# A change to a kernel

A Trainium2 kernel in raw Bass. Each change is traced through the code before it is run; then its result is given, and at the end why.

## The inputs

From the reference program:

~~~python
D_MODEL = 1024
BATCH = 1
SEQ = 1024
DEPTH = 1
DEC_BATCH = 8
DEC_SEQ = 4
PAST_LEN = 512
PAGE_SIZE = 128
H_M = 4
DK_M = 128
DV_M = 128
W_M = H_M * DV_M
H_F = 8
DH_F = 64
W_F = H_F * DH_F
D_FF = -(-8 * D_MODEL // (3 * 256)) * 256
PLE_DIM = 256
CHUNK = 128
Q_BLOCK = 128
EPS = 1e-6
F_SCALE = DH_F ** -0.5
K_SCALE_M = DK_M ** -0.5
SPLIT_SIZES = (W_M, W_M, W_M, W_M, H_M, H_M, W_F, W_F, W_F, H_F, D_MODEL, D_MODEL)
D_IN = sum(SPLIT_SIZES)
kernel_name = 'mlstm_fox_gated_hybrid_step'
_drawn_inputs = setup_inputs
def setup_inputs(seed: int = 0) -> dict:
    key = jax.random.key(seed)
    ks = iter(jax.random.split(key, 48))
    f32 = jnp.float32
    def nrm(shape, scale):
        return jax.random.normal(next(ks), shape, f32) * scale
    n_pages = PAST_LEN // PAGE_SIZE
    n_used = DEC_BATCH * n_pages
    n_pool = n_used + n_used // 4
    page_table = jax.random.permutation(next(ks), n_pool)[:n_used].reshape(DEC_BATCH, n_pages).astype(jnp.int32)
    return {
        'x_prompt': nrm((BATCH, SEQ, D_MODEL), 1.0),
        'x_sample': nrm((DEC_BATCH, DEC_SEQ, D_MODEL), 1.0),
        'p_prompt': nrm((DEPTH, BATCH, SEQ, PLE_DIM), 1.0),
        'p_sample': nrm((DEPTH, DEC_BATCH, DEC_SEQ, PLE_DIM), 1.0),
        'cache_k': nrm((DEPTH, n_pool, PAGE_SIZE, H_F, DH_F), 1.0),
        'cache_v': nrm((DEPTH, n_pool, PAGE_SIZE, H_F, DH_F), 1.0),
        'cache_logf': jax.nn.log_sigmoid(2.5 + nrm((DEPTH, n_pool, PAGE_SIZE, H_F), 1.0)),
        'state_C': nrm((DEPTH, DEC_BATCH, H_M, DK_M, DV_M), 0.1),
        'state_n': nrm((DEPTH, DEC_BATCH, H_M, DK_M), 0.1),
        'state_m': nrm((DEPTH, DEC_BATCH, H_M), 1.0),
        'page_table': page_table,
        'g_mix': 1.0 + nrm((DEPTH, D_MODEL), 0.02),
        'w_in': nrm((DEPTH, D_MODEL, D_IN), D_MODEL ** -0.5),
        'b_mi': nrm((DEPTH, H_M), 0.1),
        'b_mf': jnp.linspace(3.0, 6.0, H_M, dtype=f32)[None, :] + nrm((DEPTH, H_M), 0.1),
        'b_ff': jnp.linspace(1.0, 4.0, H_F, dtype=f32)[None, :] + nrm((DEPTH, H_F), 0.1),
        'g_mh': 1.0 + nrm((DEPTH, H_M, DV_M), 0.02),
        'g_qn': 1.0 + nrm((DEPTH, DH_F), 0.02),
        'g_kn': 1.0 + nrm((DEPTH, DH_F), 0.02),
        'w_pa': nrm((DEPTH, W_M, D_MODEL), W_M ** -0.5),
        'w_pb': nrm((DEPTH, W_F, D_MODEL), W_F ** -0.5),
        'w_out': nrm((DEPTH, D_MODEL, D_MODEL), D_MODEL ** -0.5),
        'g_ffn': 1.0 + nrm((DEPTH, D_MODEL), 0.02),
        'w_gu': nrm((DEPTH, D_MODEL, 2 * D_FF), D_MODEL ** -0.5),
        'w_down': nrm((DEPTH, D_FF, D_MODEL), D_FF ** -0.5),
        'g_ple': 1.0 + nrm((DEPTH, D_MODEL), 0.02),
        'w_ple_gate': nrm((DEPTH, D_MODEL, D_MODEL), D_MODEL ** -0.5),
        'w_ple_proj': nrm((DEPTH, PLE_DIM, D_MODEL), PLE_DIM ** -0.5),
    }
def setup_inputs(seed=0):
    import zlib
    import numpy as np
    out = dict(_drawn_inputs(seed))
    spreads = {}
    factors = {'g_mh': 8.0, 'g_qn': 8.0, 'g_kn': 2.798, 'g_ffn': 4.319, 'g_ple': 8.0}
    for name, (base, spread) in spreads.items():
        noise = np.random.default_rng([zlib.crc32(name.encode()), seed]).standard_normal(out[name].shape)
        drawn = base * np.exp(spread * noise) if base else spread * noise
        out[name] = jnp.asarray(drawn.astype(out[name].dtype))
    for name, factor in factors.items():
        out[name] = (out[name] * factor).astype(out[name].dtype)
    return out
~~~

## The kernel

This version passes the check below. Parts that the changes do not touch are left out, as marked.

~~~python
from contextlib import ExitStack
import concourse.bass as bass
from concourse import mybir
F32 = mybir.dt.float32
F32R = mybir.dt.float32r
BF16 = mybir.dt.bfloat16
I32 = mybir.dt.int32
ALU = mybir.AluOpType
ACT = mybir.ActivationFunctionType
AX = mybir.AxisListType
P = 128
D = 1024
KC = D // P
SEQ = 1024
DB, DS = 8, 4
NS = DB * DS
T = SEQ + NS
NT = 3
TW = T // NT
HT = T // 4
HM, DM = 4, 128
HF, DH = 8, 64
W = 512
NCH = SEQ // P
PAGES, PAGE = 4, 128
# ... lines 26 to 31 left out
GB = 4
# ... lines 33 to 35 left out
def program(nc, a, o):
    ctx = ExitStack()
    with ctx:
        def at(name, kb, shape, dt=F32):
            return nc.alloc_sbuf_tensor_at(name, shape, dt, offset=BASE + kb)
# ... lines 41 to 45 left out
        ROOM = 212800
        b01 = [ctx.enter_context(nc.psum_tensor(f"bank{i}", [P, 512], F32)) for i in range(2)]
        PAIR = [ctx.enter_context(nc.psum_tensor(f"pair{i}", [P, 1024], F32)) for i in range(3)]
        BANK = b01 + [PAIR[i][:, j * 512:(j + 1) * 512] for i in range(3) for j in range(2)]
# ... lines 50 to 176 left out
        XR = at("XR", ROOM - KC * T * 4, [P, KC, T])
# ... lines 178 to 198 left out
        raw, wha, wla, gs, after = [], [], [], [], []
# ... lines 200 to 206 left out
        t_base = top[0]
# ... lines 208 to 216 left out
        hst5 = at("hst5", t_base + (KC + HM) * T * 4, [P, HM, T])
# ... lines 218 to 221 left out
        rv = [at("rv0", rv_at, [P, TW]), at("rv1", rv_at + TW * 4, [P, TW]), take("rv2", [P, TW])]
        assert top[0] <= attn_consts_end, top[0]
        sqt = tmp
        rvB = at("rvB", attn_consts, [P, T])
        FSZ = 4 * HT * 2 * 4
        xfh, xfl = [], []
# ... lines 228 to 230 left out
        wfh = take("wfh", [P, 7, 4 * P], F32R)
        wfl = take("wfl", [P, 7, 4 * P], F32R)
# ... lines 233 to 235 left out
        t1_at = t_base - 2 * KC * P * 4 * 2 - 256 - 2 * FSZ
        assert s_end <= t1_at
        for f, where in enumerate((t_base, t_base + 2 * FSZ, t_base + 4 * FSZ, t_base + 6 * FSZ, t1_at, late, late + 2 * FSZ)):
            xfh.append(at(f"xfh{f}", where, [P, 4, 2 * HT], F32R))
            xfl.append(at(f"xfl{f}", where + FSZ, [P, 4, 2 * HT], F32R))
        t3x_at = t1_at + 2 * FSZ
        t3x = at("t3x", t3x_at, [P, 4, 2 * HT])
# ... lines 243 to 248 stand in the diff
        pTl = take("pTl", [P, 2, T], F32R)
        pjh = take("pjh", [P, 2, D], F32R)
# ... lines 251 to 256 left out
        s1 = at("s1", rv_at, [P, 2, HT])
        top[0] = attn_consts
        v6 = take("v6", [P, 2, HT])
        v7 = take("v7", [P, 2, HT])
        assert top[0] <= attn_consts_end
        top[0] = ROOM - KC * T * 4
        sg1 = take("sg1", [P, 2, HT])
        up1 = take("up1", [P, 2, HT])
        up2 = take("up2", [P, 2, HT])
        sg2 = take("sg2", [P, 2, HT])
        hst = [take(f"hst{j}", [P, 2, 2 * HT]) for j in range(2)]
        assert top[0] <= ROOM - KC * T * 2
        pjs = at("pjs", wf_end, [P, 3, TW])
        wdr, wdh, wdl, hbr, hbh, hbl = [], [], [], [], [], []
        for j, (where, h_where) in enumerate(((t3x_at, wf_end), (t1_at, t1_at + 3 * D * 4), (late, late + 3 * D * 4))):
            wdr.append(at(f"wdr{j}", where, [P, D]))
            wdh.append(at(f"wdh{j}", where + D * 4, [P, D], F32R))
# ... lines 274 to 298 left out
        def lg_bank(i):
            at = i % 2 * 512 if i < 4 else 0
            return pA[:, at:at + (i + 1) * P]
        def tp_bank(i):
            at = i % 2 * 512 if i < 4 else 0
# ... lines 304 to 381 left out
        qs_done = sem("qs_done")
# ... lines 383 to 386 left out
        u_mm = sem("u_mm")
# ... lines 388 to 468 left out
        rv_done = again("rv_done")
# ... lines 470 to 478 left out
        pj_outa = again("pj_outa")
        pj_st = [again(f"pj_st{i}") for i in range(3)]
        ra_ld = [again("ra_ld0"), again("ra_ld1")]
        ws_done = again("ws_done")
        wf_hi = again("wf_hi")
        wf_lo = again("wf_lo")
        xnorm = again("xnorm")
        t3_done = again("t3_done")
        t1_done = again("t1_done")
        t2_done = again("t2_done")
        t4_done = again("t4_done")
        xf_hi = again("xf_hi")
        xf_lo = [again(f"xf_lo{i}") for i in range(7)]
        p_mm = again("p_mm")
        s1_done = again("s1_done")
        ev_done = again("ev_done")
        g1_done = again("g1_done")
        sl2_done = again("sl2_done")
        h1_done = again("h1_done")
        h2_done = again("h2_done")
        hf_st = [again("hf_st0"), again("hf_st1")]
# ... lines 500 to 525 left out
        XTILES = NCH + 1
# ... lines 527 to 540 left out
        TAIL = (2, 2)
        IN3 = sum(sum(x) for x in FILL) + sum(TAIL)
# ... lines 543 to 568 stand in the diff
            if n % NFF == NFF - 1:
                eng.wait_ge(dn_mm, KC * (n // NFF + 1))
            else:
                eng.wait_ge(kd_mm, n + 1 - n // NFF)
        def bank_down(c):
            return BANK[(c + 6) % 8][:, 0:TW]
        def bank_gate(v):
            return BANK[(6, 7, 0, 1)[v % 4]][:, 0:TW]
        def bank_proj(u):
# ... lines 578 to 592 stand in the diff
            return range(FIRST + halves_before(g, i) // 6, FIRST + (halves_before(g, i) + FILL[g][i]) // 6)
        FILL_END = FIRST + halves_before(HF - 1, NCH) // 6, FIRST + IN3 // 6
        block = ctx.enter_context(nc.Block())
        @block.sync
        def _(sp):
# ... lines 598 to 606 left out
            def store_unit(u):
                i = u % XTILES
                rows = trows(i)
                sp.wait_ge(unit_out, u + 1)
                sp.dma_start(plane(u // XTILES)[i * P:i * P + rows, :], stage[0:rows, u % 3]).then_inc(unit_st[u % 3], 16)
# ... lines 612 to 690 left out
            def load_qk(g):
                if g:
                    sp.wait_ge(qk_lo, 2 * g)
                rows = slice(g * DH, (g + 1) * DH)
# ... lines 695 to 708 left out
            def load_pages(g, first, last):
                for n in range(first, last):
                    at_p = g * GB * PAGES + n
# ... lines 712 to 783 left out
            for c in range(2, KC):
# ... lines 785 to 791 left out
                if c >= 4:
                    k = 2 * (c - 4)
                    sp.dma_start(XR[:, k:k + 2, :], a["xT"].rearrange("(k p) t -> p k t", p=P)[:, k:k + 2, :]).then_inc(xr_in, 16)
# ... lines 795 to 804 left out
            def store_x(c):
                sp.wait_ge(x5_done, 3 * c + 6)
                sp.dma_start(o["xS"][c * P:(c + 1) * P, :], XR[:, c, :]).then_inc(xs_st, 16)
            def load_hidden(n):
                for j in range(2):
                    cols = slice(j * FF + n * P, j * FF + (n + 1) * P)
                    sp.dma_start(rawG[:] if n == 0 and j == 0 else rawA[n % 2][:, j], chunked("w_gu")[:, :, cols]).then_inc(ra_ld[n % 2], 16)
            def store_hidden(n):
                sp.wait_ge(h1_done, 2 * n + 2)
# ... lines 814 to 820 stand in the diff
                    sp.wait_ge(a_mm, 36)
                    sp.dma_start(pin[:], a["pT"].rearrange("(k p) t -> p k t", p=P)).then_inc(p_in, 16)
                    sp.dma_start(pjr[:], chunked("w_ple_proj")).then_inc(pj_in, 16)
                    sp.wait_ge(t_done, 30)
                    load_hidden(0)
# ... lines 826 to 828 left out
                store_x(c)
            for u in range(NT * KC):
# ... lines 831 to 849 stand in the diff
                sp.dma_start(wdr[j][:], a["w_down"][0][k * P:(k + 1) * P, :]).then_inc(wd_in[j], 16)
                if t == 0:
                    sp.wait_ge(hf_st[k % 2], 32 * (k // 2 + 1))
# ... lines 853 to 859 stand in the diff
            def load_proj(v):
                t, c = v // KC, v % KC
# ... lines 862 to 873 left out
            store_hidden(PAIRS - 2)
            load_down(1)
            load_down(2)
            store_hidden(PAIRS - 1)
            for n in range(3, STEPS):
                load_down(n)
                if n == 3:
                    for j in range(2):
                        sp.wait_ge(hf_st[j], 16 * PAIRS)
                    sp.wait_ge(xs_st, 16 * KC)
                    sp.dma_start(XR[:], o["xS"].rearrange("(k p) t -> p k t", p=P)).then_inc(xr2_in, 16)
# ... lines 885 to 900 left out
        def _(pool):
# ... lines 902 to 1014 left out
            for n in range(10):
                if n < 2:
                    pool.wait_ge(f_mm, 3 * (FIRST + CHUNKS - 1 + n))
                elif n < 6:
# ... lines 1019 to 1024 left out
                if n == 1:
                    pool.wait_ge(h5_in, 16)
                    for h in range(HM):
                        nc.gpsimd.tensor_tensor(rvm[:, h, :], hst5[:, h, :], hst5[:, h, :], ALU.mult).then_inc(hsq, 1)
# ... lines 1029 to 1033 left out
            def add_squares(n):
# ... lines 1035 to 1037 left out
                nc.gpsimd.tensor_tensor(rv[t][:], rv[t][:], sqt[:, t, :], ALU.add).then_inc(sum5, 1)
            for c in range(KC - 2):
                for t in range(NT):
                    add_squares(NT * c + t)
                pool.wait_ge(o_mm, NT * c + 9)
# ... lines 1043 to 1079 stand in the diff
                if c == 1:
                    if t == 2:
                        pool.wait_ge(ss7_mm, 1)
                    nc.gpsimd.tensor_tensor(sqs[:, t % 2, :], sqa[:, 0, :], sqa[:, 1, :], ALU.add).then_inc(sq7, 1)
                else:
                    pool.wait_ge(sq7, 7 * t + c - 1)
                    nc.gpsimd.tensor_tensor(sqs[:, t % 2, :], sqs[:, t % 2, :], sqa[:, c % 4, :], ALU.add).then_inc(sq7, 1)
            for n in range(STEPS):
                pool.wait_ge(wd_hi, n + 1)
                nc.gpsimd.tensor_tensor(wdl[n % 3][:], wdr[n % 3][:], wdh[n % 3][:].bitcast(F32), ALU.subtract).then_inc(wd_lo, 1)
                if n >= 8 and n % 4 == 0 and n < 40:
                    j = n // 4 - 2
                    pool.wait_ge(gw_hi, j + 1)
                    nc.gpsimd.tensor_tensor(gwl[:, j], gwr[j % 2][:], gwh[:, j].bitcast(F32), ALU.subtract).then_inc(gw_lo, 1)
                for t, first in ((0, NFF + 3), (1, 2 * NFF + 3)):
                    if first < n < first + KC:
                        add_square7(t, n - first)
# ... lines 1097 to 1100 left out
        def _(act):
# ... lines 1102 to 1126 left out
            def unit_evac(u):
                rows = trows(u % XTILES)
# ... lines 1129 to 1265 left out
            def high_qk(g, which):
# ... lines 1267 to 1269 left out
                dst, src = ((qst, qd), (khh, kd))[which]
# ... lines 1271 to 1290 left out
            for g in range(HF):
                for i in range(NCH):
# ... lines 1293 to 1299 left out
                    done = halves_before(g, i)
# ... lines 1301 to 1304 left out
            done = halves_before(HF - 1, NCH)
# ... lines 1306 to 1345 left out
            for n in range(HM * NT):
                h, t = n // NT, n % NT
                act.wait_ge(hss_mm, n + 1)
                nc.scalar.activation(rvm[:, h, t * TW:(t + 1) * TW], BANK[4 + n % 4][:, 0:TW], ACT.Ln, scale=1.0 / DM, bias=epsc[:]).then_inc(hln, 1)
# ... lines 1350 to 1355 left out
            for h in range(HM):
                act.wait_ge(hm_done, h + 1)
                nc.scalar.copy(acth[:, h, :], rvm[:, h, :]).then_inc(hm_hi, 1)
                if h < 3:
                    sigmoid5(5 + h)
            with act.Fori(0, 2) as g:
                for c in range(4):
                    act.wait_ge(g5_in[c % 2], g * 32 + 16 * (c // 2) + 80)
                    nc.scalar.activation(gs[c % 2][:], gs[c % 2][:], ACT.Sigmoid).then_inc(g5_sig, 1)
                    for t in range(NT):
                        act.wait_ge(t_done, g * 12 + 3 * c + t + 1 + 6)
                        act.sem_inc(spare, 1)
# ... lines 1368 to 1380 stand in the diff
                    for k in range(2):
                        nc.scalar.copy(pTh[:, k, :], pin[:, k, :]).then_inc(pt7_hi, 1)
                if c == 2:
                    act.wait_ge(pj_in, 16)
                    for k in range(2):
                        nc.scalar.copy(pjh[:, k, :], pjr[:, k, :]).then_inc(pj_hi, 1)
# ... lines 1387 to 1393 stand in the diff
                    act.wait_ge(sum5, 3 * c + t + 1)
                    nc.scalar.activation(sqt[:, t, :], XR[:, c, cut(t)], ACT.Square).then_inc(sq5, 1)
            for t in range(NT):
                act.wait_ge(ss5_mm, t + 1)
                nc.scalar.activation(rv[t][:], BANK[4 + t][:, 0:TW], ACT.Ln, scale=1.0 / D, bias=epsc[:]).then_inc(act_own, 1)
            for t in range(NT):
                act.wait_ge(act_own, 5 + t + 1)
                nc.scalar.activation(rvB[:, cut(t)], rv[t][:], ACT.Exp, scale=-0.5).then_inc(rv_done, 1)
            def proj_out(u):
# ... lines 1403 to 1440 stand in the diff
                for s in range(2):
                    act.wait_ge(ev_done, event(n, "c11", s))
                    nc.scalar.activation(sg1[:, s], sg1[:, s], ACT.Silu).then_inc(g1_done, 1)
                if more:
                    for f in range(2, 7):
                        high_weight(n + 1, f)
                for s in range(2):
                    act.wait_ge(ev_done, event(n, "g2", s))
                    nc.scalar.activation(sg2[:, s], sg2[:, s], ACT.Silu).then_inc(sl2_done, 1)
            def square7(t, c):
                act.wait_ge(x6_done, KC * t + c + 1)
                x = XR[:, c, cut(t)]
# ... lines 1453 to 1457 left out
            def rms7(t):
                act.wait_ge(ss7_mm, t + 1)
                nc.scalar.activation(rv7[:, t], BANK[2 + t // 2][:, 0:TW], ACT.Ln, scale=1.0 / D, bias=epsc[:]).then_inc(act_own, 1)
# ... lines 1461 to 1496 left out
        def _(dve):
# ... lines 1498 to 1723 left out
            def low_t(g, u):
# ... lines 1725 to 1729 left out
                nc.vector.tensor_tensor(tl[at_c].rearrange("p a t -> p (a t)"), tmp[:, t, :],
                                        th[at_c].rearrange("p a t -> p (a t)").bitcast(F32), ALU.subtract).then_inc(t_lo, 1)
            with dve.Fori(0, 2) as g:
                own.enter(g, 12)
                for u in range(12):
# ... lines 1735 to 1741 left out
                    own.step(nc.vector.tensor_tensor(tmp[:, t, :], BANK[u % 4][:, 0:TW], gs[c % 2][:, t * TW:(t + 1) * TW], ALU.mult))
                    nc.vector.tensor_tensor(tmp[:, t, :], tmp[:, t, :], tpart[:, bass.ds(g * 4 + c, 1), t * TW:(t + 1) * TW].rearrange("p a t -> p (a t)"),
                                            ALU.add).then_inc(t_done, 1)
# ... lines 1745 to 1747 left out
                own.leave(2)
            dve.wait_ge(xr_in, 64)
# ... lines 1750 to 1760 stand in the diff
                        dve.wait_ge(pt7_hi, k + 1)
                        nc.vector.tensor_tensor(pTl[:, k, :], pin[:, k, :], pTh[:, k, :].bitcast(F32), ALU.subtract).then_inc(pt7_lo, 1)
                if c == 3:
# ... lines 1764 to 1782 stand in the diff
                nc.vector.tensor_copy(pjs[:, u % 3, :], bank_proj(u)).then_inc(pj_outd, 1)
            dve.wait_ge(rv_done, NT)
            dve.wait_ge(xs_st, 16 * KC)
# ... lines 1786 to 1845 stand in the diff
                    dve.wait_ge(ev_done, event(n, "v7", s))
                    if n:
                        dve.wait_ge(h2_done, 2 * n - 1 + s)
                    nc.vector.tensor_tensor(up2[:, s], v7[:, s], bank_p(n, 4, s), ALU.add).then_inc(ev_done, 1)
                    nc.vector.tensor_tensor(v6[:, s], v6[:, s], bank_p(n, 4, s), ALU.add).then_inc(ev_done, 1)
                for s in range(2):
                    dve.wait_ge(p_mm, at_p + 10 + s)
                    if n:
                        dve.wait_ge(h1_done, 2 * n - 1 + s)
                    nc.vector.tensor_tensor(up1[:, s], v7[:, s], bank_p(n, 5, s), ALU.add).then_inc(ev_done, 1)
                if n >= 2:
                    dve.wait_ge(hf_st[n % 2], 32 * (n // 2))
                for s in range(2):
                    dve.wait_ge(g1_done, 2 * n + s + 1)
                    dve.wait_ge(ev_done, event(n, "u1", s))
                    nc.vector.tensor_tensor(hst[n % 2][:, 0, sub(s)], sg1[:, s], up1[:, s], ALU.mult).then_inc(h1_done, 1)
                for s in range(2):
                    dve.wait_ge(p_mm, at_p + 12 + s)
                    dve.wait_ge(ev_done, event(n, "w", s))
                    nc.vector.tensor_tensor(sg2[:, s], v6[:, s], bank_p(n, 6, s), ALU.add).then_inc(ev_done, 1)
            hidden2(PAIRS - 1)
# ... lines 1867 to 1910 left out
        def _(pe):
# ... lines 1912 to 1915 left out
            def unit(u, squares=0):
                q, i = u // XTILES, u % XTILES
                rows = trows(i)
# ... lines 1919 to 1956 left out
            for u in range(2 * XTILES, 3 * XTILES):
                if u == 2 * XTILES + 2:
                    pe.wait_ge(rows_done, 1)
                    for i in range(XTILES):
                        bank, c = (3, i) if i < 5 else (4, i - 5)
                        rows = trows(i)
# ... lines 1963 to 2143 left out
            def values4(g):
                pe.wait_ge(pt4_done, g + 1)
                nc.tensor.matmul(BANK[2 + g][:], pT4[0:NS, PAGES, :], v4[:], start=True, stop=False)
                for i in range(PAGES):
                    for b in range(GB):
                        rows = slice(b * NS, (b + 1) * NS)
# ... lines 2150 to 2220 left out
            with pe.Fori(0, KC // 2) as g:
                for u in range(6):
# ... lines 2223 to 2229 left out
                    product(BANK[u % 3][:, 0:TW], chunks8((wha, wla), j), [lambda k, b=b: b[:, k, t * TW:(t + 1) * TW] for b in (th, tl)],
                            range(KC)).then_inc(o_mm, 1)
            def sums5():
                pe.wait_ge(sum5, 3 * KC + 3)
                for t in range(NT):
                    nc.tensor.matmul(BANK[4 + t][:, 0:TW], ones[:], rv[t][:], start=True, stop=True).then_inc(ss5_mm, 1)
            pe.wait_ge(pt7_lo, 2)
            pe.wait_ge(pj_lo, 2)
            for u in range(NT * KC):
# ... lines 2239 to 2241 left out
                if u >= 4:
                    projected(pe, u - 4)
                product(bank_proj(u), [lambda k, b=b: b[:, k, c * P:(c + 1) * P] for b in (pjh, pjl)],
                        [lambda k, b=b: b[:, k, cut(t)] for b in (pTh, pTl)], range(2)).then_inc(pj_mm, 1)
                if u == 2:
# ... lines 2247 to 2277 stand in the diff
                t, k = n // NFF, n % NFF
                pe.wait_ge(wd_lo, n + 1)
                pe.wait_ge(hb_lo, n + 1)
                for c in range(KC):
                    if n == 0:
                        pe.wait_ge(ev_done, event(PAIRS - 1, ("w", "u1", "g2", "v7")[c // 2], c % 2))
                    elif k == 0 and t == 2 and c < 4:
                        pe.wait_ge(pgn, 5 + c)
                    elif k == 0 and t:
# ... lines 2287 to 2294 left out
            def gates7(t):
                pe.wait_ge(x6_done, KC * (2 if t else 1) + 5 + t // 2)
                pe.wait_ge(sq7, 7 * t + 7)
                nc.tensor.matmul(BANK[2 + t // 2][:, 0:TW], ones[:], sqs[:, t % 2, :], start=True, stop=True).then_inc(ss7_mm, 1)
# ... lines 2299 to 2323 left out
ROWS = ("rows", (3 * HM + HF, T))
def kernel(**inputs):
# ... lines 2326 to 2329 left out
    arrays, ins, outs = {}, {}, {}
# ... lines 2331 to 2341 left out
        ins[name] = nc.dram_tensor(f"in_{name}", x.shape, mybir.dt.from_np(x.dtype), kind="ExternalInput").ap()
    for name, shape in OUTS:
        outs[name] = nc.dram_tensor(f"out_{name}", shape, F32, kind="ExternalOutput").ap()
    for name, shape in SCRATCH:
        outs[name] = nc.dram_tensor(f"scratch_{name}", shape, F32, kind="Internal").ap()
    outs["rows"] = nc.dram_tensor("scratch_rows", ROWS[1], F32, kind="Internal").ap()
# ... lines 2348 to 2354 left out
~~~

## The check

Each version is built for the chip and then run in the instruction-level simulator with its race detector on. The run must end, and the outputs must be finite and agree with the reference within bounds. A version can fail by a data race, a semaphore race, a deadlock, NaN or inf, wrong values, a read of memory that it has not written, or a refusal by the build. The simulator fills memory that was never written with NaN and refuses most reads of bytes that still belong to an earlier tile. The race detector takes semaphore waits and drains, with what follows from them, as order. Queue order serves between TensorE's matmuls and transposes, except in the row-tile case below; on another engine it does not order a compute instruction's write after an earlier compute instruction's read, whatever the distance. It also counts as data races, when nothing orders them, two engines on one PSUM bank and 32-partition quadrant, reads included; two matmuls from different row tiles of one tiling mode into one bank and quadrant; and two Pool instructions in which different Q7 cores both read or both write the same 16 partitions, the cores being counted from each operand's start partition. A wait on an engine's compute instruction covers its earlier compute instructions. Most reads of SBUF or PSUM bytes last written under another tensor's name are refused, padding included.

## Change 1, to the kernel above

~~~diff
--- before.py
+++ after.py
@@ -243,6 +243,7 @@
         rawA = [at("rawA0", t_base - 2 * KC * P * 4, [P, 2, KC, P]), at("rawA1", t_base - 4 * KC * P * 4, [P, 2, KC, P])]
         assert t3x_at + FSZ <= t_base - 2 * KC * P * 4
         rawG = at("rawG", after[0], [P, KC, P])
+        hst0 = at("hst_first", t_base - 2 * KC * P * 4, [P, 2, 2 * HT])
         assert t_base - KC * P * 4 >= after[1]
         top[0] = late
         pTh = take("pTh", [P, 2, T], F32R)
@@ -543,26 +544,33 @@
         UNITS4 = 3 * CHUNKS - IN3 // 2
         assert IN3 % 6 == 0 and UNITS4 == 18
         PAIRS, STEPS = NFF, NT * NFF
-        HIGHS = [(f, i) for i in range(4) for f in (0, 2, 3)] + [(f, i) for f in (1, 4, 6, 5) for i in range(4)]
-        def half(k, h):
-            return XR[:, k, :].rearrange("p (t h i) -> p h t i", t=NT, h=2)[:, h]
+        HIGHS = [(x, m) for x in ("b11", "b21", "b12", "b22", "t3", "t2", "t4", "t1") for m in range(2)]
+        FORM = {"b11": 0, "t2": 1, "b21": 2, "t3": 3, "b12": 4, "t1": 4, "t4": 5, "b22": 6}
+        PJ_DVE = 5
+        def weights_before(n):
+            return 7 * n - 3 if n else 0
+        def products_before(n):
+            return 14 * n - 6 if n else 0
+        def x_form(x, m):
+            if x == "t3":
+                return t3x[:, 2 * m:2 * m + 2].rearrange("p k (t i) -> p k t i", t=NT)
+            first, h = {"b11": (0, 0), "t2": (0, 0), "b12": (0, 1), "t1": (0, 1), "b21": (4, 0), "t4": (4, 0), "b22": (4, 1)}[x]
+            return XR[:, first + 2 * m:first + 2 * m + 2, :].rearrange("p k (t h i) -> p h k t i", t=NT, h=2)[:, h]
+        def split_form(buf, x, m):
+            return buf[FORM[x]][:, 2 * m:2 * m + 2].rearrange("p k (t i) -> p k t i", t=NT)
         def thirds(x):
             return x.rearrange("p (t i) -> p t i", t=NT)
-        def b11(i):
-            return half(i, 0)
-        def b12(i):
-            return half(i, 1)
-        def b21(i):
-            return half(4 + i, 0)
-        def b22(i):
-            return half(4 + i, 1)
         def blocks_of(n):
             gate, up = rawA[n % 2][:, 0] if n else rawG, rawA[n % 2][:, 1]
             return gate[:, 0:4], gate[:, 4:], up[:, 0:4], up[:, 4:]
         def weight_form(n, f):
             a11, a12, a21, a22 = blocks_of(n)
+            if n == 0:
+                return (a11, a12, a21, a22)[f]
             s2, s3 = (sx[:, j].rearrange("p (k n) -> p k n", k=4) for j in range(2))
             return (a11, s2, a12, s3, a21, a22, a12)[f]
+        def weight_slot(n, f):
+            return f if n else 3 + f
         def sub(s):
             return slice(s * HT, (s + 1) * HT)
         def stepped(eng, n):
@@ -578,15 +586,17 @@
             return BANK[(3, 7, 0, 1)[u % 4]][:, 0:TW]
         def bank_p(n, f, s):
             return BANK[(14 * n + 2 * f + s) % 8][:, 0:HT]
+        def bank_first(h, up, s):
+            return BANK[(6 + 4 * h + 2 * up + s) % 8][:, 0:HT]
         EVENTS = [("v6", 0), ("v6", 1), ("c11", 0), ("c11", 1), ("v7", 0), ("v7", 1), ("u2", 0), ("w", 0), ("u2", 1), ("w", 1),
                   ("u1", 0), ("u1", 1), ("g2", 0), ("g2", 1)]
         def event(n, what, s):
-            return 14 * n + EVENTS.index((what, s)) + 1
+            return 14 * (n - 1) + EVENTS.index((what, s)) + 1
         def projected(eng, u):
-            if u < 8:
+            if u < PJ_DVE:
                 eng.wait_ge(pj_outd, u + 1)
             else:
-                eng.wait_ge(pj_outa, u - 7)
+                eng.wait_ge(pj_outa, u - PJ_DVE + 1)
         def halves_before(g, i):
             return sum(sum(x) for x in FILL[:g]) + sum(FILL[g][:i])
         def chunks_ended(g, i):
@@ -814,7 +824,7 @@
                 sp.wait_ge(h2_done, 2 * n + 2)
                 rows = o["hf"][n * P:(n + 1) * P, :].rearrange("p (t h i) -> p h t i", t=NT, h=2)
                 for h in range(2):
-                    sp.dma_start(rows[:, h], thirds(hst[n % 2][:, h])).then_inc(hf_st[n % 2], 16)
+                    sp.dma_start(rows[:, h], thirds((hst[n % 2] if n else hst0)[:, h])).then_inc(hf_st[n % 2], 16)
             for c in range(KC):
                 load_piece(8 + c, c % 2, chunked("w_out")[:, :, c * P:(c + 1) * P], KC)
                 if c == 1:
@@ -831,19 +841,22 @@
                 c, t = u // NT, u % NT
                 projected(sp, u)
                 sp.dma_start(o["pjT"][c * P:(c + 1) * P, cut(t)], pjs[:, u % 3, :]).then_inc(pj_st[u % 3], 16)
-            sp.wait_ge(t2_done, 4)
-            sp.wait_ge(xf_lo[3], 4)
+            sp.wait_ge(t2_done, 2)
+            sp.wait_ge(xf_lo[3], 2)
             load_hidden(1)
-            for n in range(2, PAIRS):
-                sp.wait_ge(wf_lo, 7 * (n - 1))
+            store_hidden(0)
+            sp.wait_ge(hf_st[0], 32)
+            load_hidden(2)
+            for n in range(3, PAIRS):
+                sp.wait_ge(wf_lo, weights_before(n - 1))
                 load_hidden(n)
                 store_hidden(n - 2)
             def load_down(n):
                 t, k, j = n // NFF, n % NFF, n % 3
                 if n == 0:
-                    sp.wait_ge(wf_lo, 7 * PAIRS)
+                    sp.wait_ge(wf_lo, weights_before(PAIRS))
                 elif n < 3:
-                    sp.wait_ge(p_mm, 14 * PAIRS - 6 + 2 * n)
+                    sp.wait_ge(p_mm, products_before(PAIRS) - 6 + 2 * n)
                 else:
                     sp.wait_ge(wd_lo, n - 2)
                     sp.wait_ge(hb_lo, n - 2)
@@ -853,7 +866,7 @@
                 sp.dma_start(hbr[j][:], o["hf"][k * P:(k + 1) * P, cut(t)]).then_inc(hb_in[j], 16)
             def load_gate7(j):
                 if j < 2:
-                    sp.wait_ge(p_mm, 14 * PAIRS)
+                    sp.wait_ge(p_mm, products_before(PAIRS))
                 else:
                     sp.wait_ge(gw_lo, j - 1)
                 sp.dma_start(gwr[j % 2][:].rearrange("p (k n) -> p k n", k=KC), chunked("w_ple_gate")[:, :, j * P:(j + 1) * P]).then_inc(gw_in[j % 2], 16)
@@ -1043,37 +1056,28 @@
                 split_piece(c + 10, c // 2 + 6, c % 2, wha[c % 2][:], wla[c % 2][:])
             for n in range(NT * (KC - 2), NT * KC):
                 add_squares(n)
-            def low_form(f, i, src):
-                pool.wait_ge(xf_hi, HIGHS.index((f, i)) + 1)
-                nc.gpsimd.tensor_tensor(thirds(xfl[f][:, i]), src(i), thirds(xfh[f][:, i]).bitcast(F32), ALU.subtract).then_inc(xf_lo[f], 1)
-            for i in range(4):
-                pool.wait_ge(t3_done, i + 1)
-                nc.gpsimd.tensor_tensor(b12(i), b12(i), b11(i), ALU.subtract).then_inc(t1_done, 1)
-                low_form(0, i, b11)
-            for i in range(4):
-                low_form(2, i, b21)
-            for i in range(4):
-                low_form(4, i, b12)
-            for i in range(4):
-                low_form(6, i, b22)
+            def low_weight(n, f):
+                pool.wait_ge(wf_hi, weights_before(n) + f + 1)
+                nc.gpsimd.tensor_tensor(wfl[:, f].rearrange("p (k n) -> p k n", k=4), weight_form(n, f),
+                                        wfh[:, f].rearrange("p (k n) -> p k n", k=4).bitcast(F32), ALU.subtract).then_inc(wf_lo, 1)
             for n in range(1, PAIRS):
                 a11, a12, a21, a22 = blocks_of(n)
+                sums = 4 * (n - 1)
                 pool.wait_ge(ra_ld[n % 2], 32 * (n // 2 + 1))
-                pool.wait_ge(wf_lo, 7 * n)
+                pool.wait_ge(wf_lo, weights_before(n))
                 if n == 1:
                     for j in range(3):
                         pool.wait_ge(pj_st[j], 16 * KC)
+                    low_weight(1, 0)
                 nc.gpsimd.tensor_tensor(weight_form(n, 3), a11, a21, ALU.subtract).then_inc(ws_done, 1)
-                pool.wait_ge(ws_done, 4 * n + 1)
+                pool.wait_ge(ws_done, sums + 1)
                 nc.gpsimd.tensor_tensor(a21, a21, a22, ALU.add).then_inc(ws_done, 1)
-                pool.wait_ge(ws_done, 4 * n + 2)
+                pool.wait_ge(ws_done, sums + 2)
                 nc.gpsimd.tensor_tensor(weight_form(n, 1), a21, a11, ALU.subtract).then_inc(ws_done, 1)
-                for f in range(7):
-                    pool.wait_ge(wf_hi, 7 * n + f + 1)
-                    nc.gpsimd.tensor_tensor(wfl[:, f].rearrange("p (k n) -> p k n", k=4), weight_form(n, f),
-                                            wfh[:, f].rearrange("p (k n) -> p k n", k=4).bitcast(F32), ALU.subtract).then_inc(wf_lo, 1)
+                for f in range(1 if n == 1 else 0, 7):
+                    low_weight(n, f)
                     if f == 2:
-                        pool.wait_ge(wf_lo, 7 * n + 3)
+                        pool.wait_ge(wf_lo, weights_before(n) + 3)
                         nc.gpsimd.tensor_tensor(a12, a12, weight_form(n, 1), ALU.subtract).then_inc(ws_done, 1)
             def add_square7(t, c):
                 pool.wait_ge(sqr7, KC * t + c + 1)
@@ -1368,13 +1372,15 @@
                         nc.scalar.copy(th[:, bass.ds(g * 4 + c, 1), t * TW:(t + 1) * TW].rearrange("p a t -> p (a t)"), tmp[:, t, :]).then_inc(t_hi, 1)
             def high_weight(n, f):
                 act.wait_ge(ra_ld[n % 2], 32 * (n // 2 + 1))
-                if f in (1, 3, 4):
-                    act.wait_ge(ws_done, 4 * n + 3)
-                if f == 6:
-                    act.wait_ge(ws_done, 4 * n + 4)
-                if n:
-                    act.wait_ge(p_mm, 14 * (n - 1) + 2 * f + 2)
-                nc.scalar.copy(wfh[:, f].rearrange("p (k n) -> p k n", k=4), weight_form(n, f)).then_inc(wf_hi, 1)
+                if n and f in (1, 3, 4):
+                    act.wait_ge(ws_done, 4 * n - 1)
+                if n and f == 6:
+                    act.wait_ge(ws_done, 4 * n)
+                if n == 1 and f >= 3:
+                    act.wait_ge(p_mm, 6 if f < 5 else 8)
+                if n > 1:
+                    act.wait_ge(p_mm, products_before(n - 1) + 2 * f + 2)
+                nc.scalar.copy(wfh[:, weight_slot(n, f)].rearrange("p (k n) -> p k n", k=4), weight_form(n, f)).then_inc(wf_hi, 1)
             for c in range(KC):
                 if c == 1:
                     act.wait_ge(p_in, 16)
@@ -1387,7 +1393,7 @@
                 if c == 4:
                     act.wait_ge(pt7_lo, 2)
                     act.wait_ge(pj_lo, 2)
-                for f in {4: (0, 1, 2), 5: (3, 4), 6: (5, 6)}.get(c, ()):
+                for f in {4: (0, 1), 5: (2,), 6: (3,)}.get(c, ()):
                     high_weight(0, f)
                 for t in range(NT):
                     act.wait_ge(x5_done, 3 * c + t + 4)
@@ -1403,38 +1409,54 @@
                 act.wait_ge(pj_mm, u + 1)
                 act.wait_ge(pj_st[u % 3], 16 * (u // 3))
                 nc.scalar.copy(pjs[:, u % 3, :], bank_proj(u)).then_inc(pj_outa, 1)
-            def high_form(f, i, src):
-                nc.scalar.copy(thirds(xfh[f][:, i]), src(i)).then_inc(xf_hi, 1)
-            for i in range(4):
-                for u in range(8 + 4 * i, 12 + 4 * i):
+            def high_form(x, m):
+                if x in ("b11", "b12"):
+                    act.wait_ge(xnorm, 2 * m + 2)
+                elif x in ("b21", "b22"):
+                    act.wait_ge(xnorm, 2 * m + 6)
+                elif x == "t3":
+                    act.wait_ge(t3_done, m + 1)
+                elif x == "t2":
+                    act.wait_ge(t2_done, m + 1)
+                elif x == "t4":
+                    act.wait_ge(t4_done, m + 1)
+                else:
+                    act.wait_ge(t1_done, m + 1)
+                    act.wait_ge(p_mm, 8)
+                nc.scalar.copy(split_form(xfh, x, m), x_form(x, m)).then_inc(xf_hi, 1)
+            def silu_first(h, out, done):
+                for s in range(2):
+                    act.wait_ge(p_mm, 4 * h + s + 1)
+                    nc.scalar.activation(out[:, s], bank_first(h, 0, s), ACT.Silu).then_inc(done, 1)
+            out = PJ_DVE
+            for count, (x, m) in zip((3, 3, 3, 2, 2, 2, 2, 2), HIGHS):
+                for u in range(out, out + count):
                     proj_out(u)
-                act.wait_ge(xnorm, 2 * i + 2)
-                high_form(0, i, b11)
-                high_form(2, i, b21)
-                act.wait_ge(t3_done, i + 1)
-                nc.scalar.copy(xfh[3][:, i], t3x[:, i]).then_inc(xf_hi, 1)
-            for i in range(4):
-                act.wait_ge(t2_done, i + 1)
-                high_form(1, i, b11)
-            def rest_of_forms():
-                for i in range(4):
-                    act.wait_ge(t1_done, i + 1)
-                    high_form(4, i, b12)
-                for i in range(4):
-                    high_form(6, i, b22)
-                for i in range(4):
-                    act.wait_ge(t4_done, i + 1)
-                    high_form(5, i, b21)
-            for n in range(PAIRS):
-                at_p = 14 * n + 1
+                out += count
+                high_form(x, m)
+            high_form("t3", 0)
+            high_form("t3", 1)
+            silu_first(0, v6, g1_done)
+            high_form("t2", 0)
+            high_form("t2", 1)
+            high_weight(1, 0)
+            high_form("t4", 0)
+            high_form("t4", 1)
+            silu_first(1, v7, sl2_done)
+            high_weight(1, 1)
+            high_weight(1, 2)
+            high_form("t1", 0)
+            high_form("t1", 1)
+            for f in range(3, 7):
+                high_weight(1, f)
+            for n in range(1, PAIRS):
+                at_p = products_before(n) + 1
                 more = n + 1 < PAIRS
                 for s in range(2):
                     act.wait_ge(p_mm, at_p + s)
-                    if n:
+                    if n > 1:
                         act.wait_ge(ev_done, event(n - 1, "c11", s))
                     nc.scalar.copy(s1[:, s], bank_p(n, 0, s)).then_inc(s1_done, 1)
-                if n == 0:
-                    rest_of_forms()
                 if more:
                     high_weight(n + 1, 0)
                     high_weight(n + 1, 1)
@@ -1750,11 +1772,9 @@
             def low_weights(forms):
                 for f in forms:
                     dve.wait_ge(wf_hi, f + 1)
-                    nc.vector.tensor_tensor(wfl[:, f].rearrange("p (k n) -> p k n", k=4), weight_form(0, f),
-                                            wfh[:, f].rearrange("p (k n) -> p k n", k=4).bitcast(F32), ALU.subtract).then_inc(wf_lo, 1)
-                    if f == 2:
-                        dve.wait_ge(wf_lo, 3)
-                        nc.vector.tensor_tensor(blocks_of(0)[1], blocks_of(0)[1], weight_form(0, 1), ALU.subtract).then_inc(ws_done, 1)
+                    at_f = weight_slot(0, f)
+                    nc.vector.tensor_tensor(wfl[:, at_f].rearrange("p (k n) -> p k n", k=4), weight_form(0, f),
+                                            wfh[:, at_f].rearrange("p (k n) -> p k n", k=4).bitcast(F32), ALU.subtract).then_inc(wf_lo, 1)
             for c in range(KC):
                 if c == 2:
                     for k in range(2):
@@ -1764,19 +1784,12 @@
                     for k in range(2):
                         dve.wait_ge(pj_hi, k + 1)
                         nc.vector.tensor_tensor(pjl[:, k, :], pjr[:, k, :], pjh[:, k, :].bitcast(F32), ALU.subtract).then_inc(pj_lo, 1)
-                    a11, a12, a21, a22 = blocks_of(0)
-                    dve.wait_ge(ra_ld[0], 32)
-                    nc.vector.tensor_tensor(weight_form(0, 3), a11, a21, ALU.subtract).then_inc(ws_done, 1)
-                    dve.wait_ge(ws_done, 1)
-                    nc.vector.tensor_tensor(a21, a21, a22, ALU.add).then_inc(ws_done, 1)
-                    dve.wait_ge(ws_done, 2)
-                    nc.vector.tensor_tensor(weight_form(0, 1), a21, a11, ALU.subtract).then_inc(ws_done, 1)
-                low_weights({5: (0, 1, 2), 6: (3, 4), 7: (5, 6)}.get(c, ()))
+                low_weights({5: (0, 1), 6: (2,), 7: (3,)}.get(c, ()))
                 for t in range(NT):
                     u = 3 * c + t
                     dve.wait_ge(o_mm, u + 7)
                     nc.vector.tensor_tensor(XR[:, c, cut(t)], XR[:, c, cut(t)], BANK[u % 3][:, 0:TW], ALU.add).then_inc(x5_done, 1)
-            for u in range(8):
+            for u in range(PJ_DVE):
                 dve.wait_ge(pj_mm, u + 1)
                 if u >= 3:
                     dve.wait_ge(pj_st[u % 3], 16 * (u // 3))
@@ -1786,60 +1799,78 @@
             def normed5(k):
                 nc.vector.scalar_tensor_tensor(out=XR[:, k, :], in0=XR[:, k, :], scalar=gv[:, HM + k:HM + k + 1], in1=rvB[:],
                                                op0=ALU.mult, op1=ALU.mult).then_inc(xnorm, 1)
-            def low_form(f, i, src):
-                dve.wait_ge(xf_hi, HIGHS.index((f, i)) + 1)
-                nc.vector.tensor_tensor(thirds(xfl[f][:, i]), src(i), thirds(xfh[f][:, i]).bitcast(F32), ALU.subtract).then_inc(xf_lo[f], 1)
-            def t3(i):
-                return thirds(t3x[:, i])
-            for i in range(4):
-                normed5(i)
-                normed5(4 + i)
-                dve.wait_ge(xnorm, 2 * i + 2)
-                nc.vector.tensor_tensor(t3(i), b22(i), b12(i), ALU.subtract).then_inc(t3_done, 1)
-            for i in range(4):
-                dve.wait_ge(t1_done, i + 1)
-                dve.wait_ge(xf_lo[0], i + 1)
-                nc.vector.tensor_tensor(b11(i), t3(i), b11(i), ALU.add).then_inc(t2_done, 1)
-            for i in range(4):
-                low_form(1, i, b11)
-            for i in range(4):
-                low_form(3, i, t3)
-            def forms_t4():
-                for i in range(4):
-                    dve.wait_ge(xf_lo[2], i + 1)
-                    nc.vector.tensor_tensor(b21(i), b21(i), b11(i), ALU.subtract).then_inc(t4_done, 1)
+            def low_form(x, m):
+                dve.wait_ge(xf_hi, HIGHS.index((x, m)) + 1)
+                nc.vector.tensor_tensor(split_form(xfl, x, m), x_form(x, m), split_form(xfh, x, m).bitcast(F32), ALU.subtract).then_inc(xf_lo[FORM[x]], 1)
+            def hidden_first(h, gate, gate_done, done):
+                for s in range(2):
+                    dve.wait_ge(p_mm, 4 * h + s + 3)
+                    dve.wait_ge(gate_done, s + 1)
+                    nc.vector.tensor_tensor(hst0[:, h, sub(s)], gate[:, s], bank_first(h, 1, s), ALU.mult).then_inc(done, 1)
+            for k in range(4):
+                normed5(k)
+            for m in range(2):
+                normed5(4 + m)
+                low_form("b11", m)
+            for m in range(2):
+                normed5(6 + m)
+            for x in ("b21", "b12", "b22"):
+                for m in range(2):
+                    low_form(x, m)
+            dve.wait_ge(xnorm, KC)
+            for m in range(2):
+                nc.vector.tensor_tensor(x_form("t3", m), x_form("b22", m), x_form("b12", m), ALU.subtract).then_inc(t3_done, 1)
+            for m in range(2):
+                low_form("t3", m)
+            for m in range(2):
+                dve.wait_ge(xf_lo[4], m + 1)
+                dve.wait_ge(t3_done, m + 1)
+                nc.vector.tensor_tensor(x_form("t1", m), x_form("b12", m), x_form("b11", m), ALU.subtract).then_inc(t1_done, 1)
+            for m in range(2):
+                dve.wait_ge(xf_lo[0], m + 1)
+                dve.wait_ge(t1_done, m + 1)
+                nc.vector.tensor_tensor(x_form("t2", m), x_form("t3", m), x_form("b11", m), ALU.add).then_inc(t2_done, 1)
+            for m in range(2):
+                low_form("t2", m)
+            hidden_first(0, v6, g1_done, h1_done)
+            for m in range(2):
+                dve.wait_ge(xf_lo[2], m + 1)
+                nc.vector.tensor_tensor(x_form("t4", m), x_form("b21", m), x_form("t2", m), ALU.subtract).then_inc(t4_done, 1)
+            for m in range(2):
+                low_form("t4", m)
+            hidden_first(1, v7, sl2_done, h2_done)
+            for m in range(2):
+                low_form("t1", m)
+            dve.wait_ge(xf_lo[4], 4)
+            dve.wait_ge(xf_lo[1], 2)
             def hidden2(n):
                 for s in range(2):
                     dve.wait_ge(sl2_done, 2 * n + s + 1)
                     nc.vector.tensor_tensor(hst[n % 2][:, 1, sub(s)], sg2[:, s], up2[:, s], ALU.mult).then_inc(h2_done, 1)
-            for n in range(PAIRS):
-                at_p = 14 * n + 1
-                if n:
+            for n in range(1, PAIRS):
+                at_p = products_before(n) + 1
+                if n > 1:
                     hidden2(n - 1)
                 for s in range(2):
                     dve.wait_ge(p_mm, at_p + 2 + s)
-                    dve.wait_ge(s1_done, 2 * n + s + 1)
-                    if n:
+                    dve.wait_ge(s1_done, 2 * n + s - 1)
+                    if n > 1:
                         dve.wait_ge(ev_done, event(n - 1, "g2", s))
+                    else:
+                        dve.wait_ge(h1_done, s + 1)
                     nc.vector.tensor_tensor(v6[:, s], s1[:, s], bank_p(n, 1, s), ALU.add).then_inc(ev_done, 1)
-                if n == 0:
-                    forms_t4()
-                    dve.wait_ge(t4_done, 4)
-                    dve.wait_ge(xf_lo[4], 4)
-                    dve.wait_ge(xf_lo[1], 4)
                 for s in range(2):
                     dve.wait_ge(p_mm, at_p + 4 + s)
                     if n:
                         dve.wait_ge(h1_done, 2 * n - 1 + s)
                     nc.vector.tensor_tensor(sg1[:, s], s1[:, s], bank_p(n, 2, s), ALU.add).then_inc(ev_done, 1)
-                if n == 0:
-                    for i in range(4):
-                        low_form(5, i, b21)
                 for s in range(2):
                     dve.wait_ge(p_mm, at_p + 6 + s)
                     dve.wait_ge(ev_done, event(n, "v6", s))
-                    if n:
+                    if n > 1:
                         dve.wait_ge(ev_done, event(n - 1, "u1", s))
+                    else:
+                        dve.wait_ge(h2_done, s + 1)
                     nc.vector.tensor_tensor(v7[:, s], v6[:, s], bank_p(n, 3, s), ALU.add).then_inc(ev_done, 1)
                 for s in range(2):
                     dve.wait_ge(p_mm, at_p + 8 + s)
@@ -2247,31 +2278,48 @@
                     sums5()
             def form_product(n, f, s):
                 q = 2 * f + s
-                if n == 0 and q < 8:
-                    if q < 4:
-                        projected(pe, NT * KC - (2, 1, 4, 4)[q])
-                    if q == 4:
-                        pe.wait_ge(rv_done, NT)
-                    if q == 7:
-                        projected(pe, NT * KC - 3)
+                if n == 1 and q < 8:
+                    pe.wait_ge((g1_done, h1_done, sl2_done, h2_done)[f], s + 1)
                 elif q < 8:
                     pe.wait_ge(ev_done, event(n - 1, ("v7", "w", "u1", "g2")[f], s))
                 elif q < 10:
-                    pe.wait_ge(s1_done, 2 * n + s + 1)
+                    pe.wait_ge(s1_done, 2 * n + s - 1)
                 else:
                     pe.wait_ge(ev_done, event(n, ("v6", "c11")[f - 5], s))
                 w, x = (wfh, wfl), (xfh, xfl)
                 out = bank_p(n, f, s)
                 for k in range(4):
-                    if n == 0 and s == 0:
-                        pe.wait_ge(xf_lo[f], k + 1)
+                    if n == 1 and s == 0 and k == 0:
+                        pe.wait_ge(xf_lo[f], 4 if f == 4 else 2)
                     for i, j in ((0, 0), (0, 1), (1, 0)):
                         ins = nc.tensor.matmul(out, w[i][:, f, k * P:(k + 1) * P], x[j][f][:, k, sub(s)],
                                                start=k == 0 and (i, j) == (0, 0), stop=k == 3 and (i, j) == (1, 0))
                 ins.then_inc(p_mm, 1)
-            for n in range(PAIRS):
+            def first_product(h, up, s):
+                q = 4 * h + 2 * up + s
+                if q == 0:
+                    pe.wait_ge(rv_done, NT)
+                if q in (1, 2, 3, 5):
+                    projected(pe, NT * KC - (0, 3, 2, 1, 0, 4)[q])
+                out = bank_first(h, up, s)
+                for j in range(2):
+                    x, slot = FORM[("b11", "b21", "b12", "b22")[2 * h + j]], 3 + 2 * up + j
+                    for k in range(4):
+                        if q % 4 == 0 and k % 2 == 0:
+                            pe.wait_ge(xf_lo[x], k // 2 + 1)
+                        if h == 0 and s == 0 and k == 0:
+                            pe.wait_ge(wf_lo, 2 * up + j + 1)
+                        for a, b in ((wfh, xfh), (wfh, xfl), (wfl, xfh)):
+                            ins = nc.tensor.matmul(out, a[:, slot, k * P:(k + 1) * P], b[x][:, k, sub(s)],
+                                                   start=(j, k) == (0, 0) and (a, b) == (wfh, xfh), stop=(j, k) == (1, 3) and a is wfl)
+                ins.then_inc(p_mm, 1)
+            for h in range(2):
+                for up in range(2):
+                    for s in range(2):
+                        first_product(h, up, s)
+            for n in range(1, PAIRS):
                 for f in range(7):
-                    pe.wait_ge(wf_lo, 7 * n + f + 1)
+                    pe.wait_ge(wf_lo, weights_before(n) + f + 1)
                     for s in range(2):
                         form_product(n, f, s)
             def down(n):
~~~

### Trace

1. Hunks in order:
- Allocation: `hst0` ("hst_first", [P,2,528]) over `rawA0`.
- Helpers: `HIGHS`, `FORM`, `weights_before`, `products_before`, `x_form`, `split_form`, `weight_slot`, `PJ_DVE = 5`, `bank_first`; `event` now based on n-1; `projected` split at 5.
- sync: `store_hidden` uses `hst0` for n=0; load and store order for n=1,2; new `wf_lo` and `p_mm` counts.
- Pool: input forms removed; `low_weight`; `ws_done` counts moved.
- Scalar: `high_weight` waits and slots; projection copies interleaved with `high_form`; `silu_first`; loop from n=1.
- Vector: four weight lows; `normed5`, forms of two chunks, `hidden_first`; loop from n=1.
- TensorE: `form_product` waits, `first_product`, loop from n=1.

2. Sizes. T=1056, TW=352, HT=264, FSZ=4·264·2·4=8448. `hst0` takes 2·528·4=4224 bytes at `t_base`-8192, while `rawA0[:,0]` holds 4096. Does its 128-byte tail damage the up weights of n=0? Their readers are the Scalar copies and the Vector lows (`wf_lo` 1..4). `hidden_first(0)` waits `p_mm` >= 3, and that product waited `wf_lo` >= 4. The tail is dead by then. `load_hidden(2)` follows `sp.wait_ge(hf_st[0], 32)`, so the store has landed.

3. `t3x` spans `t_base`-16640 to `t_base`-8192 and `rawA1` starts at `t_base`-16384. `load_hidden(1)` waits `t2_done` 2 and `xf_lo[3]` 2. The Scalar read of `t3x` precedes its low form through `xf_hi`, and the Vector reads carry those two counters. This is ordered.

4. Weight arithmetic. n=0 gives 4 splits, so `weights_before(1)=4`, then 11. Slots 3..6 hold a11, a12, a21, a22, and `slot = 3+2*up+j` pairs them with b11, b21 or b12, b22, which is the plain product. For n=1, slots 3 and 4 are overwritten after `p_mm` 6 (last gate product q=5), and 5 and 6 after 8. `ws_done` is 1,2,3,4 for n=1: the Scalar waits are 3 and 4. Counts agree.

5. Banks. `bank_first` gives 6,7,0,1,2,3,4,5 for q=0..7. Earlier users: 4, 5, 6 held the norm sums (`rv_done` 3), 7,0,1,3 held projections 21,22,23,20, and `projected(24-(3,2,1))` plus `24-4` name exactly those. For n=1, `bank_p` gives 6,7,0,1,2,3,4,5 again and waits for `g1_done`, `h1_done`, `sl2_done`, `h2_done` in that order. Then `s1_done` s+1 and events 1..4 match. A middle trip n=2: 28%8=4, last read by v7 of n=1, which is the wait used. No bank conflict appears.

6. Projection split. Vector does u=0..4, Scalar 5..23: counts 3+3+3+2+2+2+2+2=19. `projected(5)` is `pj_outa` 1. Slot waits `16*(u//3)` hold. The `HIGHS` index order equals the Scalar issue order: b11, b21, b12, b22, then t3, t2, t4, t1. The indices are consistent.

7. The input forms are now written while projections are still running. Which buffers do they land on? `xfh`/`xfl` starts are `t_base`, +2FSZ, +4FSZ, +6FSZ, `t1_at`, `late`, `late+2*FSZ`. Form 6 (b22) is thus `xfh6` at `late`+16896. At `top[0] = late` the projection operands are taken: `pTh` 2·1056·4=8448 bytes, `pTl` 8448, then `pjh` at `late`+16896, 8192 bytes. `xfh6` starts exactly on `pjh`.

8. Before the change, slots 4, 6, 5 were written in `rest_of_forms()`, after the Scalar engine waited for `p_mm` 2. Those products had themselves waited `projected(22)` and `projected(23)`, so every reader of `pjh` had ended. Does the new code keep such a wait? Running the loop from `out=5`: after b11,0 out is 8; b11,1 at 11; b21,0 at 14; b21,1 at 16; b12,0 at 18; b12,1 at 20; b22,0 at 22; b22,1 at 24. So `high_form("b22", 0)` is issued after `proj_out(21)`, whose wait is `pj_mm` >= 22. That covers products u=0..21 only.

9. Its other wait is `act.wait_ge(xnorm, 2 * m + 6)` = 6, a Vector counter. The Vector engine's waits up to there are `pj_mm` 5, `rv_done` and `xs_st`; none reaches product 22. `pj_st` waits inside `proj_out` go back to earlier units. So nothing orders TensorE's products 22 and 23 before this write.

10. Do the bytes truly meet? b22,0 writes `xfh6[:, 0:2]`, 2·528·4=4224 bytes, at `late`+16896 to +21120. Products 22 and 23 have c=22//3=23//3=7 and read `pjh[:, k, 896:1024]`. For k=0 that is bytes 3584..4096 of `pjh`, inside the 4224. The product `(pjh, pTh)` and `(pjh, pTl)` both read it. A Scalar write and TensorE reads touch the same SBUF bytes without order. The Trainium skill's overview says the engines run in parallel and synchronise only through semaphores.

11. Could product 22 be forced to finish first anyway? It may start once `projected(18)` holds, so in time it probably has run, but the detector counts semaphore order, not time. Product 23 needs only `projected(19)`. b22,1 comes after `proj_out(23)`, so that half is ordered, but the first half is not.

12. Remaining places. `xfh5` at `late` (t4) is written after `silu_first(0, ...)`, which waits `p_mm` 2; only q=1's `projected(21)` lies behind that, but the Scalar engine itself passed `pj_mm` 24 earlier, so it is ordered. Slot 4's reuse by t1 waits `p_mm` 8. No cycle shows: `high_weight(1,1)` needs the Pool sums, which need `pj_st`, all issued before.

13. Forecast: values and counters look right, and timing will probably let the projections read their weights before the overwrite. The b22 first-half copy over `pjh` while products 22 and 23 carry no ordering is present on every schedule in the happens-before sense, and should be reported as a data race. A refused read under another name would need the Scalar engine to get ahead, which is less likely.

Verdict before the run: it fails with a data race (chance of passing: 5 in 100).

### Result

The version failed with a data race.

~~~text
RaceCondition: Single-core race (core 0)
WRITE(xfh6_194) without proper synchronization with prior op READ(pjh_203) which is PE instruction #5480, but this WRITE is only synchronized with PE instructions through #5472.
Prior Instruction I-15062 :  PE Matmult out=[dt.float32@bank1_set:[[512, 128], [1, 352]]] in=[dt.float32r@pTl_202_set+704:[[2112, 128], [1, 352]], dt.float32r@pjh_203_set+896:[[2048, 128], [1, 128]]] start_tensor_calc=False stop_tensor_calc=False tile_size=(128, 128) tile_position=(0, 0) 
Current Instruction I-4938 : ACT TensorCopy wait:S[qs_done]>=6 out=[dt.float32r@xfh6_194_set:[[2112, 128], [1, 1056]]] in=[dt.float32@XR_143_set+4400:[[8448, 128], [352, 6], [1, 176]]]  update:S[u_mm]++1
~~~

## Trying a fix

Steps 8 to 10 found it. The write to xfh6_194 from XR+4400 under wait 6 is high_form("b22", 0). pjh+896 with pTl+704 into bank 1 is product 23; PE order through #5472 ends at product 21. That copy must follow proj_out(23).

~~~diff
--- before.py
+++ after.py
@@ -1430,5 +1430,5 @@
                     nc.scalar.activation(out[:, s], bank_first(h, 0, s), ACT.Silu).then_inc(done, 1)
             out = PJ_DVE
-            for count, (x, m) in zip((3, 3, 3, 2, 2, 2, 2, 2), HIGHS):
+            for count, (x, m) in zip((3, 3, 3, 2, 2, 3, 3, 0), HIGHS):
                 for u in range(out, out + count):
                     proj_out(u)
~~~

The counts still sum to 19, but unit 23 now precedes both b22 copies, so pj_mm 24 orders every projection read before them; xf_hi carries that to the Vector writes of xfl6. Products need only earlier evacuations and stores, so no wait cycle appears. The main risk is a second race hidden behind the first, in left-out allocations or the later n = 1 handover; the recounted banks and counters make passing likely. Chance of passing: 84 in 100.

The patched version passed the check.

The pass confirms that copying both b22 halves after `proj_out(23)` supplies the missing order, and that no second fault was hidden in the simulator; the patched version was not run on a chip. The patch cures the fault in the program itself. It gives up the interleaving of the first b22 half, and of the second b12 half by one unit, with the last projection copies. The try's argument against a wait cycle also rests on left-out lines of TensorE's projection loop; the pass settles it for the simulator.

## Why change 1 failed

The deciding rule is the Trainium skill's overview: engines run in parallel and synchronise only through semaphores. A counter therefore orders an overwrite only after the readers that its value covers, and the last reader of the shared bytes has to be among them.

Before the change, `rest_of_forms()` stood behind the whole loop over `range(8 + 4 * i, 12 + 4 * i)`. The Scalar engine had thus passed `pj_mm` >= 24 in `proj_out(23)` before it copied b22, besides the `p_mm` wait that the trace names.

A chip has the same unordered overwrite and could corrupt the last projections; whether its timing would do so is not run.

The trace in hindsight. The forecast was right, and steps 7 to 10 decided the case.

Step 9 was incomplete: it leaves out the Vector engine's `pj_st` waits and the `xf_hi` >= 1 wait in `low_form("b11", 0)`, which comes before `normed5(5)`. That count follows `proj_out(7)`, so it carries only `pj_mm` 8, and the conclusion stands.

Step 12 was incomplete too: a wait for `p_mm` 2 also covers the TensorE instructions issued earlier, products 22 and 23 included, so more than `projected(21)` lies behind it. Its conclusion that the t4 copy is ordered holds. The step also passes over the Vector write of `xfl6` in `low_form("b22", 0)`, which waited for `xf_hi` >= 7 and so had only `pj_mm` 22 behind it before the patch. What lies under `xfl6` stands in left-out lines, and the patch puts `pj_mm` 24 before this write too.

Step 11's view that product 22 had probably run already is a guess about time and did not carry the verdict. Step 13's doubt about a refused read under another name is settled for this run, where the race was reported.

The pass of the patched version settles steps 2 to 5, the `PJ_DVE` split and the `HIGHS` order of step 6, and step 12's conclusions for the simulator; the copy counts of step 6 are what the patch altered. The trace named no second fault, and none showed.

To carry over. When copies into a reused buffer are interleaved with the last readers of the old tensor, work out the loop counter at each copy and compare the semaphore value reached there with the last reader that shares bytes.
